# A change to a kernel

A Trainium2 kernel in Tile. Each change is traced through the code before it is run; then its result is given, and at the end why.

## The inputs

From the reference program:

~~~python
D_MODEL = 1024
BATCH = 1
SEQ = 1024
DEPTH = 1
PLE_DIM = 256
N_BRANCH = 4
BRANCH_W = D_MODEL // N_BRANCH
N_IN_BLOCKS = 10
CONV_A_WIDTH = 3
ATT_HEADS = 4
ATT_HEAD_DIM = BRANCH_W // ATT_HEADS
DSW_GROUPS = ((128, 1), (512, 4), (2048, 16))
SGU_CHUNK = 128
SGU_GROUPS = 4
CONF_KERNEL = 31
FFN_HIDDEN = -(-8 * D_MODEL // (3 * 256)) * 256
EPS = 1e-6
kernel_name = 'hybrid_parallel_gated_mixers'
_first_inputs = setup_inputs
_narrow_inputs = setup_inputs
~~~

The reference program's inputs, by name, type and shape:

~~~text
x: float32 [1, 1024, 1024]
p: float32 [1, 1, 1024, 256]
g_mix: float32 [1, 1024]
w_in: float32 [1, 1024, 2560]
conv_a: float32 [1, 3, 256]
sgu_ln_g: float32 [1, 256]
sgu_ln_b: float32 [1, 256]
sgu_w: float32 [1, 4, 128, 128]
sgu_b: float32 [1, 4, 128]
conf_dw: float32 [1, 31, 256]
conf_ln_g: float32 [1, 256]
conf_ln_b: float32 [1, 256]
w_branch: float32 [1, 4, 256, 1024]
w_merge_gate: float32 [1, 4, 1024, 1024]
w_out: float32 [1, 1024, 1024]
g_ffn: float32 [1, 1024]
w_ffn_in: float32 [1, 1024, 5632]
w_ffn_out: float32 [1, 2816, 1024]
g_ple: float32 [1, 1024]
w_ple_gate: float32 [1, 1024, 1024]
w_ple_proj: float32 [1, 256, 1024]
g_final: float32 [1024]
~~~

## The kernel

This version passes the check below.

~~~python
import math
from contextlib import ExitStack
import concourse.bass as bass
import concourse.tile as tile
from concourse import mybir
from concourse._compat import with_exitstack
F32 = mybir.dt.float32
F32R = mybir.dt.float32r
AF = mybir.ActivationFunctionType
ALU = mybir.AluOpType
P = 128
S = 1024
D = 1024
KD = D // P
NB = S // P
HID = 2816
NJ = HID // P
CA = 3
CK = 31
EPS = 1e-6
NEG = 3.0e38
CHUNKS = (2, 4, 4, 4, 4, 4)
V_GMIX, V_GFFN, V_GPLE, V_GFIN = 0, 8, 16, 24
V_CA = 32
V_CK = V_CA + 2 * CA
V_LNG = V_CK + 2 * CK
V_LNB = V_LNG + 2
V_END = V_LNB + 2
@with_exitstack
def mixers_kernel(ctx, tc, xT, pT, vec, mask, sgu_ln, sgu_wT, sgu_b, w_in, w_gate, w_br, w_out,
                  w_fi, w_fo, w_pg, w_pp, outT):
    nc = tc.nc
    const = ctx.enter_context(tc.tile_pool(name="const", bufs=1))
    xp = ctx.enter_context(tc.tile_pool(name="xp", bufs=16))
    wp = ctx.enter_context(tc.tile_pool(name="wp", bufs=2))
    gp = ctx.enter_context(tc.tile_pool(name="gp", bufs=1))
    sm = ctx.enter_context(tc.tile_pool(name="sm", bufs=4))
    psg = ctx.enter_context(tc.tile_pool(name="psg", bufs=3, space=bass.MemoryType.PSUM))
    psa = ctx.enter_context(tc.tile_pool(name="psa", bufs=2, space=bass.MemoryType.PSUM))
    SLOTS = {"T": 5, "sg": 2, "M": 8, "Y0": 4, "Y1": 8, "Y2": 4, "rs": 1}
    def T(name, dt=F32, w=S, tag="T"):
        return gp.tile([P, w], dt, tag=tag, name=name, padded_shape=[P, S], bufs=SLOTS[tag])
    def G(name):
        return psg.tile([P, S], F32, tag="g", name=name)
    def A(name):
        return psa.tile([P, 512], F32, tag="a", name=name)
    vs = const.tile([P, V_END], F32, name="vs")
    nc.sync.dma_start(vs, vec)
    epst = const.tile([P, 1], F32, name="epst")
    nc.vector.memset(epst, EPS)
    onesf = const.tile([P, P], F32, name="onesf")
    nc.vector.memset(onesf, 1.0)
    onesr = const.tile([P, P], F32R, name="onesr")
    nc.vector.tensor_copy(onesr, onesf)
    ident = const.tile([P, P], F32, name="ident")
    nc.gpsimd.affine_select(ident, onesf, pattern=[[-1, P]], compare_op=ALU.is_equal, fill=0.0,
                            base=0, channel_multiplier=1)
    def load_w(name, ap, n=S):
        out = []
        piece = min(n, 512)
        for c in range(0, n, piece):
            raw = wp.tile([P, piece], F32, tag=f"wr{piece}", name=f"{name}r{c}", bufs=2 if piece == 256 else 3)
            nc.sync.dma_start(raw, ap[:, c:c + piece] if len(ap.shape) == 2 else ap)
            hi = wp.tile([P, piece], F32R, tag=f"wh{piece}", name=f"{name}h{c}", bufs=2 if piece == 256 else 3)
            lo = wp.tile([P, piece], F32R, tag=f"wl{piece}", name=f"{name}l{c}", bufs=2 if piece == 256 else 3)
            nc.scalar.copy(hi, raw)
            nc.vector.tensor_sub(lo, raw, hi.bitcast(F32))
            out += [(hi[:, j:j + P], lo[:, j:j + P]) for j in range(0, piece, P)]
        return out
    def mm_k(ps, w, act, first, last, cols=(0, 512)):
        wh, wl = w
        ah, al = act
        n = 512
        for c in cols:
            nc.tensor.matmul(ps[:, c:c + n], wh, ah[:, c:c + n], start=first, stop=False)
        for c in cols:
            nc.tensor.matmul(ps[:, c:c + n], wh, al[:, c:c + n], start=False, stop=False)
        for c in cols:
            nc.tensor.matmul(ps[:, c:c + n], wl, ah[:, c:c + n], start=False, stop=last)
    def gemm(ps, w, acts):
        n = len(acts)
        for k in range(n):
            mm_k(ps, w[k], acts[k], k == 0, k == n - 1)
    class Norm:
        def __init__(self, name, gcol, alloc):
            self.name, self.gcol, self.parts, self.acc, self.alloc = name, gcol, [], None, alloc
        def add(self, k, x):
            g = vs[:, self.gcol + k:self.gcol + k + 1]
            hi, lo = self.alloc(f"{self.name}h{k}", k), self.alloc(f"{self.name}l{k}", k)
            nc.scalar.activation(hi, x, AF.Copy, scale=g)
            nc.vector.scalar_tensor_tensor(lo, x, g, hi.bitcast(F32), ALU.mult, ALU.subtract)
            self.parts.append((hi, lo))
            if self.acc is None:
                self.acc = T(f"{self.name}acc")
                nc.scalar.activation(self.acc, x, AF.Square)
            else:
                sq = T(f"{self.name}sq{k}")
                nc.scalar.activation(sq, x, AF.Square)
                nc.vector.tensor_add(self.acc, self.acc, sq)
        def rstd(self):
            return rsqrt_sum(self.name, self.acc, 1.0 / D, tag="rs")
    def rsqrt_sum(name, acc, scale, w=S, tag="T"):
        hi = T(name + "sh", F32R, w)
        lo = T(name + "sl", F32R, w)
        nc.scalar.copy(hi, acc)
        nc.vector.tensor_sub(lo, acc, hi.bitcast(F32))
        r = T(name + "r", F32, w, tag)
        for c in range(0, w, 512):
            n = min(512, w - c)
            ps = A(name + f"ps{c}")
            nc.tensor.matmul(ps[:, :n], onesr, hi[:, c:c + n], start=True, stop=False)
            nc.tensor.matmul(ps[:, :n], onesr, lo[:, c:c + n], start=False, stop=True)
            nc.scalar.activation(r[:, c:c + n], ps[:, :n], AF.Sqrt, bias=epst, scale=scale)
        nc.vector.reciprocal(r, r)
        return r
    def X(name, k=0):
        return xp.tile([P, S], F32R, tag="x", name=name)
    def Y(name, k):
        return T(name, F32R, S, "Y0" if k < 2 else "Y1" if k < 6 else "Y2")
    n1 = Norm("n1", V_GMIX, X)
    for k in range(KD):
        xt = T(f"x{k}", tag="M")
        nc.sync.dma_start(xt, xT[k * P:(k + 1) * P, :])
        n1.add(k, xt)
    acts = n1.parts
    maskt = T("maskt", tag="M")
    nc.sync.dma_start(maskt, mask)
    def proj_tile(i):
        w = load_w(f"wi{i}", w_in[i])
        ps = G(f"pj{i}")
        gemm(ps, w, acts)
        return ps
    rs = n1.rstd()
    qT, kT, vT = [], [], []
    for ct in range(2):
        for i, lst, nm in ((6 + ct, qT, "q"), (8 + ct, kT, "k")):
            ps = proj_tile(i)
            t = T(f"{nm}{ct}", tag="M")
            if nm == "q":
                nc.vector.scalar_tensor_tensor(t, ps, -(64.0 ** -0.5), rs, ALU.mult, ALU.mult)
            else:
                nc.vector.tensor_mul(t, ps, rs)
            lst.append(t)
    vtok = [T(f"vt{i}", tag="M") for i in range(2)]
    for ct in range(2):
        ps = proj_tile(10 + ct)
        t = T(f"v{ct}")
        nc.vector.tensor_mul(t, ps, rs)
        for half in range(2):
            pa = A(f"vtp{ct}{half}")
            for j in range(4):
                b = half * 4 + j
                nc.tensor.transpose(pa[:, j * P:(j + 1) * P], t[:, b * P:(b + 1) * P], ident)
            nc.scalar.copy(vtok[half].rearrange("p (b c) -> p b c", c=256)[:, :, ct * P:(ct + 1) * P],
                           pa.rearrange("p (b c) -> p b c", c=P))
    yb = [[T(f"yb{ct}{hl}", F32R, S, "Y0") for hl in "hl"] for ct in range(2)]
    prs = [T(f"pr{i}", tag="Y2") for i in range(2)]
    pts = [T(f"pt{i}", tag="Y2") for i in range(2)]
    for b in range(NB):
        L = (b + 1) * P
        osb = sm.tile([P, 256], F32, tag="osb", name=f"osb{b}", bufs=2)
        for h in range(4):
            ct, r0 = h // 2, (h % 2) * 64
            q = qT[ct][r0:r0 + 64, b * P:(b + 1) * P]
            sc = G(f"sc{b}{h}")
            for c in range(0, L, 512):
                n = min(512, L - c)
                nc.tensor.matmul(sc[:, c:c + n], q, kT[ct][r0:r0 + 64, c:c + n], start=True, stop=True)
            pr, pt = prs[h % 2], pts[h % 2]
            nm = sm.tile([P, 1], F32, tag="nm", name=f"nm{b}{h}")
            ls = sm.tile([P, 1], F32, tag="ls", name=f"ls{b}{h}")
            nc.vector.tensor_tensor_reduce(out=pr[:, :L], in0=sc[:, :L], in1=maskt[:, S - L:], scale=1.0,
                                           scalar=NEG, op0=ALU.add, op1=ALU.min, accum_out=nm)
            nc.scalar.activation(pr[:, :L], pr[:, :L], AF.Exp, bias=nm, scale=-1.0, accum_out=ls)
            rl = sm.tile([P, 1], F32, tag="rl", name=f"rl{b}{h}")
            nc.vector.reciprocal(rl, ls)
            for c in range(0, L, 512):
                n = min(512, L - c)
                pa = A(f"ptp{b}{h}{c}")
                for j in range(n // P):
                    nc.tensor.transpose(pa[:, j * P:(j + 1) * P], pr[:, c + j * P:c + (j + 1) * P], ident)
                nc.scalar.copy(pt[:, c:c + n], pa[:, :n])
            po = A(f"po{b}{h}")
            for j in range(b + 1):
                nc.tensor.matmul(po[:, :64], pt[:, j * P:(j + 1) * P],
                                 vtok[j // 4][:, (j % 4) * 256 + h * 64:(j % 4) * 256 + (h + 1) * 64],
                                 start=(j == 0), stop=(j == b))
            nc.vector.tensor_scalar(osb[:, h * 64:(h + 1) * 64], po[:, :64], rl, None, ALU.mult)
        pa = A(f"oT{b}")
        for ct in range(2):
            nc.tensor.transpose(pa[:, ct * P:(ct + 1) * P], osb[:, ct * P:(ct + 1) * P], ident)
        for ct in range(2):
            hi, lo = yb[ct]
            nc.scalar.copy(hi[:, b * P:(b + 1) * P], pa[:, ct * P:(ct + 1) * P])
            nc.vector.tensor_sub(lo[:, b * P:(b + 1) * P], pa[:, ct * P:(ct + 1) * P],
                                 hi[:, b * P:(b + 1) * P].bitcast(F32))
    def parts(name, t, tag):
        if tag == "X":
            hi, lo = X(name + "h"), X(name + "l")
        else:
            hi, lo = T(name + "h", F32R, S, tag), T(name + "l", F32R, S, tag)
        nc.scalar.copy(hi, t)
        nc.vector.tensor_sub(lo, t, hi.bitcast(F32))
        return hi, lo
    def causal_conv(acc, y, col, taps):
        for j in reversed(range(taps)):
            wj = vs[:, col + j:col + j + 1]
            d = taps - 1 - j
            if d == 0:
                nc.vector.tensor_scalar(acc, y, wj, None, ALU.mult)
            else:
                nc.vector.scalar_tensor_tensor(acc[:, d:], y[:, :S - d], wj, acc[:, d:], ALU.mult, ALU.add)
    cv = []
    for ct in range(2):
        ps = proj_tile(18 + ct)
        sg = T(f"cg{ct}")
        nc.vector.tensor_mul(sg, ps, rs)
        nc.scalar.activation(sg, sg, AF.Sigmoid)
        ps = proj_tile(16 + ct)
        y = T(f"cy{ct}", tag="Y1")
        nc.vector.tensor_mul(y, ps, rs)
        nc.vector.tensor_mul(y, y, sg)
        acc = T(f"cacc{ct}", tag="Y1")
        causal_conv(acc, y, V_CK + ct * CK, CK)
        cv.append(acc)
    ya = []
    for ct in range(2):
        ps = proj_tile(2 + ct)
        ac = T(f"ac{ct}", tag="sg")
        nc.vector.tensor_mul(ac, ps, rs)
        ps = proj_tile(4 + ct)
        ax = T(f"ax{ct}", tag="sg")
        nc.vector.tensor_mul(ax, ps, rs)
        nc.vector.tensor_mul(ax, ax, ac)
        causal_conv(ac, ax, V_CA + ct * CA, CA)
        ps = proj_tile(ct)
        nc.vector.tensor_mul(ax, ps, rs)
        nc.vector.tensor_mul(ax, ax, ac)
        ya.append(parts(f"ya{ct}", ax, "Y1"))
    lnb = sm.tile([P, 2, 256], F32, tag="lnb", name="lnb", bufs=1)
    nc.sync.dma_start(lnb, sgu_ln.partition_broadcast(P))
    sgc = T("sgc", F32, 6 * P, "M").rearrange("p (g c) -> p g c", c=P)
    bsg, wst = sgc[:, 0:2, :], sgc[:, 2:6, :]
    for g in range(4):
        nc.sync.dma_start(bsg[(g % 2) * 64:(g % 2) * 64 + 64, g // 2, :], sgu_b[g].partition_broadcast(64))
    nc.sync.dma_start(wst, sgu_wT)
    nc.gpsimd.affine_select(wst, wst, pattern=[[0, 4], [1, P]], compare_op=ALU.is_ge, fill=0.0, base=0,
                            channel_multiplier=-1)
    svt = [T(f"svt{i}", tag="Y1") for i in range(2)]
    for ct in range(2):
        ps = proj_tile(14 + ct)
        t = T(f"sv{ct}")
        nc.vector.tensor_mul(t, ps, rs)
        for half in range(2):
            pa = A(f"svp{ct}{half}")
            for j in range(4):
                b = half * 4 + j
                nc.tensor.transpose(pa[:, j * P:(j + 1) * P], t[:, b * P:(b + 1) * P], ident)
            nc.scalar.copy(svt[half].rearrange("p (b c) -> p b c", c=256)[:, :, ct * P:(ct + 1) * P],
                           pa.rearrange("p (b c) -> p b c", c=P))
    st = sm.tile([P, NB, 6], F32, tag="st", name="st", bufs=1)
    mv = sm.tile([P, NB, 2], F32, tag="mv", name="mv", bufs=1)
    for b in range(NB):
        v = svt[b // 4][:, (b % 4) * 256:(b % 4 + 1) * 256]
        nc.vector.bn_stats(st[:, b, :], v)
        nc.vector.bn_aggr(mv[:, b, :], st[:, b, :])
    sr = sm.tile([P, NB], F32, tag="sr", name="sr", bufs=1)
    nc.scalar.activation(sr, mv[:, :, 1], AF.Sqrt, bias=epst, scale=1.0)
    nc.vector.reciprocal(sr, sr)
    for b in range(NB):
        v = svt[b // 4][:, (b % 4) * 256:(b % 4 + 1) * 256]
        nc.vector.tensor_scalar(v, v, mv[:, b, 0:1], sr[:, b:b + 1], ALU.subtract, ALU.mult)
    for t in svt:
        tv = t.rearrange("p (b c) -> p b c", c=256)
        nc.vector.tensor_mul(tv, tv, lnb[:, 0:1, :].to_broadcast([P, 4, 256]))
        nc.vector.tensor_add(tv, tv, lnb[:, 1:2, :].to_broadcast([P, 4, 256]))
    yc = []
    for ct in range(2):
        ps = proj_tile(12 + ct)
        u = T(f"su{ct}")
        nc.vector.tensor_mul(u, ps, rs)
        mx = G(f"mx{ct}")
        for b in range(NB):
            for g2 in range(2):
                g = 2 * ct + g2
                nc.tensor.matmul(mx[g2 * 64:g2 * 64 + 64, b * P:(b + 1) * P],
                                 svt[b // 4][:, (b % 4) * 256 + g * 64:(b % 4) * 256 + (g + 1) * 64],
                                 wst[:, g, :], start=True, stop=True)
        t = T(f"sy{ct}")
        nc.vector.tensor_add(t.rearrange("p (b c) -> p b c", c=P), mx.rearrange("p (b c) -> p b c", c=P),
                             bsg[:, ct:ct + 1, :].to_broadcast([P, NB, P]))
        nc.vector.tensor_mul(t, t, u)
        yc.append(parts(f"yc{ct}", t, "Y1"))
    mu = G("cmu")
    for c in (0, 512):
        for ct in range(2):
            nc.tensor.matmul(mu[:, c:c + 512], onesf, cv[ct][:, c:c + 512], start=(ct == 0), stop=(ct == 1))
    for ct in range(2):
        nc.vector.scalar_tensor_tensor(cv[ct], mu, -1.0 / 256, cv[ct], ALU.mult, ALU.add)
    sq0, sq1 = T("csq0"), T("csq1")
    nc.scalar.activation(sq0, cv[0], AF.Square)
    nc.scalar.activation(sq1, cv[1], AF.Square)
    nc.vector.tensor_add(sq0, sq0, sq1)
    cr = rsqrt_sum("cln", sq0, 1.0 / 256)
    yd = []
    for ct in range(2):
        nc.vector.tensor_mul(cv[ct], cv[ct], cr)
        t = T(f"cs{ct}")
        nc.scalar.activation(t, cv[ct], AF.Silu, bias=vs[:, V_LNB + ct:V_LNB + ct + 1],
                             scale=vs[:, V_LNG + ct:V_LNG + ct + 1])
        yd.append(parts(f"yd{ct}", t, "Y2"))
    ys = (ya, yb, yc, yd)
    mgs = []
    for m in range(KD):
        mg = T(f"mg{m}", tag="M")
        for n, br in enumerate((0, 2, 1, 3)):
            w = load_w(f"wg{m}{br}", w_gate[br, m])
            ps = G(f"gt{m}{br}")
            gemm(ps, w, acts)
            sg = T(f"sg{m}{br}", tag="sg")
            nc.vector.tensor_mul(sg, ps, rs)
            nc.scalar.activation(sg, sg, AF.Sigmoid)
            pb = G(f"br{m}{br}")
            gemm(pb, load_w(f"wb{m}{br}", w_br[m, :, br * 256:(br + 1) * 256], 256), ys[br])
            if n == 0:
                nc.vector.tensor_mul(mg, sg, pb)
            else:
                nc.vector.tensor_mul(sg, sg, pb)
                nc.vector.tensor_add(mg, mg, sg)
        mgs.append(mg)
    mgs = [parts(f"m{m}", mg, "X") for m, mg in enumerate(mgs)]
    n2 = Norm("n2", V_GFFN, Y)
    x1 = []
    def finish_x(ps, m, norm, res, new=False):
        t = T(f"{norm.name}x{m}", tag="M") if new else res
        nc.vector.tensor_add(t, ps, res)
        norm.add(m, t)
        return t
    for m in range(KD):
        xr = T(f"xr{m}", tag="sg")
        nc.sync.dma_start(xr, xT[m * P:(m + 1) * P, :])
        ps = G(f"wo{m}")
        gemm(ps, load_w(f"wo{m}", w_out[m]), mgs)
        x1.append(finish_x(ps, m, n2, xr, True))
    r2 = n2.rstd()
    n3 = Norm("n3", V_GPLE, Y)
    x2 = []
    j = 0
    for ci, cn in enumerate(CHUNKS):
        fs = []
        k0 = j
        for _ in range(cn):
            pg = G(f"fg{j}")
            gemm(pg, load_w(f"wfg{j}", w_fi[j]), n2.parts)
            t = T(f"ft{j}", tag="sg")
            nc.vector.tensor_mul(t, pg, r2)
            nc.scalar.activation(t, t, AF.Silu)
            pu = G(f"fu{j}")
            gemm(pu, load_w(f"wfu{j}", w_fi[NJ + j]), n2.parts)
            nc.vector.tensor_mul(t, t, pu)
            nc.vector.tensor_mul(t, t, r2)
            fs.append(parts(f"f{j}", t, "X"))
            j += 1
        last = ci == len(CHUNKS) - 1
        per = 4 // cn
        for m0 in range(0, KD, per):
            w = load_w(f"wfo{ci}_{m0}", w_fo[:, m0:m0 + per, k0:k0 + cn, :], 512)
            for mm in range(per):
                m = m0 + mm
                ps = G(f"fo{ci}_{m}")
                gemm(ps, w[mm * cn:(mm + 1) * cn], fs)
                if last:
                    x2.append(finish_x(ps, m, n3, x1[m]))
                else:
                    nc.vector.tensor_add(x1[m], x1[m], ps)
    r3 = n3.rstd()
    def xparts(name, ap):
        t = T(name + "r", tag="sg")
        nc.sync.dma_start(t, ap)
        return parts(name, t, "X")
    pp = [xparts(f"pp{k}", pT[k * P:(k + 1) * P, :]) for k in range(2)]
    wpp = []
    for i in range(2):
        hi, lo = xparts(f"wpp{i}", w_pp[:, i * S:(i + 1) * S])
        wpp += [(hi[:, c:c + P], lo[:, c:c + P]) for c in range(0, S, P)]
    H = S // 2
    for hf in range(2):
        c0 = hf * H
        acc = T(f"oacc{hf}", F32, H)
        for m in range(KD):
            w = load_w(f"wpg{hf}{m}", w_pg[m])
            pg = A(f"pg{hf}{m}")
            po = A(f"pq{hf}{m}")
            for ps, ww, aa in ((pg, w, n3.parts), (po, wpp[2 * m:2 * m + 2], pp)):
                n = len(aa)
                for k in range(n):
                    mm_k(ps, ww[k], [t[:, c0:c0 + H] for t in aa[k]], k == 0, k == n - 1, cols=(0,))
            t = T(f"pt{hf}{m}", F32, H)
            nc.vector.tensor_mul(t, pg, r3[:, c0:c0 + H])
            nc.scalar.activation(t, t, AF.Sigmoid)
            nc.vector.tensor_mul(t, t, po)
            xs = x2[m][:, c0:c0 + H]
            nc.vector.tensor_add(xs, xs, t)
            if m == 0:
                nc.scalar.activation(acc, xs, AF.Square)
            else:
                nc.scalar.activation(t, xs, AF.Square)
                nc.vector.tensor_add(acc, acc, t)
        rf = rsqrt_sum(f"fin{hf}", acc, 1.0 / D, H)
        for m in range(KD):
            xs = x2[m][:, c0:c0 + H]
            nc.vector.scalar_tensor_tensor(xs, xs, vs[:, V_GFIN + m:V_GFIN + m + 1], rf, ALU.mult, ALU.mult)
            (nc.sync if m % 2 else nc.scalar).dma_start(outT[m * P:(m + 1) * P, c0:c0 + H], xs)
def _mask():
    import numpy as np
    i = np.arange(P)[:, None]
    col = np.arange(S)[None, :]
    d = i + P * (NB - 1 - col // P) - col % P
    n = ((d >= 0) & (d <= 128)).astype(np.int64)
    n += (d >= 0) & (d <= 512) & (d % 4 == 0)
    n += (d >= 0) & (d <= 2048) & (d % 16 == 0)
    out = np.full((P, S), NEG, np.float32)
    for c in (1, 2, 3):
        out[n == c] = -math.log(c)
    return out
def _layout(i):
    import numpy as np
    def tiles(w):
        k, m = w.shape
        return np.ascontiguousarray(w.reshape(k // P, P, m // P, P).transpose(2, 1, 0, 3)).reshape(m // P, P, k)
    def cols(v):
        return v.reshape(-1, P).T
    def taps(w):
        return np.concatenate([w[:, c * P:(c + 1) * P].T for c in range(2)], 1)
    a = {k: np.asarray(v) for k, v in i.items()}
    out = {}
    out["xT"] = a["x"][0].T
    out["pT"] = a["p"][0, 0].T
    out["vec"] = np.concatenate([cols(a["g_mix"][0]), cols(a["g_ffn"][0]), cols(a["g_ple"][0]), cols(a["g_final"]),
                                 taps(a["conv_a"][0]), taps(a["conf_dw"][0]),
                                 cols(a["conf_ln_g"][0]), cols(a["conf_ln_b"][0])], 1)
    out["mask"] = _mask()
    out["sgu_ln"] = np.stack([a["sgu_ln_g"][0], a["sgu_ln_b"][0]])
    out["sgu_wT"] = a["sgu_w"][0].transpose(2, 0, 1)
    out["sgu_b"] = a["sgu_b"][0]
    out["w_in"] = tiles(a["w_in"][0])
    out["w_gate"] = np.stack([tiles(w) for w in a["w_merge_gate"][0]])
    wb = a["w_branch"][0].reshape(4, 2, P, KD, P)
    out["w_br"] = wb.transpose(3, 2, 0, 1, 4).reshape(KD, P, S)
    out["w_out"] = tiles(a["w_out"][0])
    out["w_fi"] = tiles(a["w_ffn_in"][0])
    out["w_fo"] = a["w_ffn_out"][0].reshape(NJ, P, KD, P).transpose(1, 2, 0, 3)
    out["w_pg"] = tiles(a["w_ple_gate"][0])
    out["w_pp"] = a["w_ple_proj"][0].reshape(2, P, KD, P).transpose(1, 2, 0, 3).reshape(P, 2 * S)
    return {k: np.ascontiguousarray(v) for k, v in out.items()}
def kernel(**inputs):
    import numpy as np
    import concourse.bacc as bacc
    from concourse.bass_utils import run_bass_kernel_spmd as run
    nc = bacc.Bacc("TRN2", target_bir_lowering=False, num_devices=1, dynamic_dma_scratch_size=1024)
    arrays, args = {}, []
    for name, a in _layout(inputs).items():
        arrays[f"in_{name}"] = a
        args.append(nc.dram_tensor(f"in_{name}", a.shape, mybir.dt.from_np(a.dtype), kind="ExternalInput").ap())
    args.append(nc.dram_tensor("out_0", (D, S), F32, kind="ExternalOutput").ap())
    with tile.TileContext(nc) as tc:
        mixers_kernel(tc, *args)
    r = run(nc, [arrays], core_ids=[0])
    return np.ascontiguousarray(r.results[0]["out_0"].T)[None]
~~~

## The check

Each version is built for the chip and then run in the instruction-level simulator with its race detector on. The run must end, and the outputs must be finite and agree with the reference within bounds. A version can fail by a data race, a semaphore race, a deadlock, NaN or inf, wrong values, a read of memory that it has not written, or a refusal by the build. The simulator fills memory that was never written with NaN and refuses most reads of bytes that still belong to an earlier tile. Tile gives a tile its slot at its first write; tiles of one tag take their slots in the order in which the code first writes them, while other ready work may be reordered; a deadlock over slots is found when the kernel is built.

## Change 1, to the kernel above

~~~diff
--- before.py
+++ after.py
@@ -27,7 +27,7 @@
 V_LNB = V_LNG + 2
 V_END = V_LNB + 2
 @with_exitstack
-def mixers_kernel(ctx, tc, xT, pT, vec, mask, sgu_ln, sgu_wT, sgu_b, w_in, w_gate, w_br, w_out,
+def mixers_kernel(ctx, tc, xT, pT, vec, mask, sgu_ln, sgu_wT, sgu_b, w_in, w_tok, w_gate, w_br, w_out,
                   w_fi, w_fo, w_pg, w_pp, outT):
     nc = tc.nc
     const = ctx.enter_context(tc.tile_pool(name="const", bufs=1))
@@ -35,13 +35,19 @@
     wp = ctx.enter_context(tc.tile_pool(name="wp", bufs=2))
     gp = ctx.enter_context(tc.tile_pool(name="gp", bufs=1))
     sm = ctx.enter_context(tc.tile_pool(name="sm", bufs=4))
-    psg = ctx.enter_context(tc.tile_pool(name="psg", bufs=3, space=bass.MemoryType.PSUM))
+    psg = ctx.enter_context(tc.tile_pool(name="psg", bufs=2, space=bass.MemoryType.PSUM))
     psa = ctx.enter_context(tc.tile_pool(name="psa", bufs=2, space=bass.MemoryType.PSUM))
-    SLOTS = {"T": 5, "sg": 2, "M": 8, "Y0": 4, "Y1": 8, "Y2": 4, "rs": 1}
+    SLOTS = {"T": 4, "sg": 2, "at": 5, "vt": 2, "mk": 1, "sc": 1, "Y0": 4, "YA": 4, "YC": 4, "Y2": 4, "rs": 1}
+    BIG = ("at",) * 5 + ("vt",) * 2 + ("sc",)
     def T(name, dt=F32, w=S, tag="T"):
         return gp.tile([P, w], dt, tag=tag, name=name, padded_shape=[P, S], bufs=SLOTS[tag])
+    def M(name, k):
+        return T(name, tag=BIG[k])
+    turn = {"n": 0, "cycle": ("g", "g", "s")}
     def G(name):
-        return psg.tile([P, S], F32, tag="g", name=name)
+        tag = turn["cycle"][turn["n"] % len(turn["cycle"])]
+        turn["n"] += 1
+        return psg.tile([P, S], F32, tag=tag, name=name, bufs=2 if tag == "g" else 1)
     def A(name):
         return psa.tile([P, 512], F32, tag="a", name=name)
     vs = const.tile([P, V_END], F32, name="vs")
@@ -83,117 +89,199 @@
             mm_k(ps, w[k], acts[k], k == 0, k == n - 1)
     class Norm:
         def __init__(self, name, gcol, alloc):
-            self.name, self.gcol, self.parts, self.acc, self.alloc = name, gcol, [], None, alloc
+            self.name, self.gcol, self.parts, self.sums, self.alloc = name, gcol, [], [], alloc
         def add(self, k, x):
             g = vs[:, self.gcol + k:self.gcol + k + 1]
             hi, lo = self.alloc(f"{self.name}h{k}", k), self.alloc(f"{self.name}l{k}", k)
             nc.scalar.activation(hi, x, AF.Copy, scale=g)
             nc.vector.scalar_tensor_tensor(lo, x, g, hi.bitcast(F32), ALU.mult, ALU.subtract)
             self.parts.append((hi, lo))
-            if self.acc is None:
-                self.acc = T(f"{self.name}acc")
-                nc.scalar.activation(self.acc, x, AF.Square)
+            sq = T(f"{self.name}sq{k}")
+            nc.scalar.activation(sq, x, AF.Square)
+            if k == 0:
+                self.sums = [sq]
+            elif k < KD - 1:
+                nc.vector.tensor_add(self.sums[0], self.sums[0], sq)
             else:
-                sq = T(f"{self.name}sq{k}")
-                nc.scalar.activation(sq, x, AF.Square)
-                nc.vector.tensor_add(self.acc, self.acc, sq)
+                self.sums.append(sq)
         def rstd(self):
-            return rsqrt_sum(self.name, self.acc, 1.0 / D, tag="rs")
-    def rsqrt_sum(name, acc, scale, w=S, tag="T"):
-        hi = T(name + "sh", F32R, w)
-        lo = T(name + "sl", F32R, w)
-        nc.scalar.copy(hi, acc)
-        nc.vector.tensor_sub(lo, acc, hi.bitcast(F32))
+            return rsqrt_sum(self.name, self.sums, 1.0 / D, tag="rs")[0]
+    def rsqrt_sum(name, sums, scale, w=S, tag="T"):
+        nb = w // P
+        ps = A(name + "ss")
+        for b in range(nb):
+            for i, t in enumerate(sums):
+                nc.tensor.matmul(ps[:, b:b + 1], t[:, b * P:(b + 1) * P], onesf[:, 0:1], start=(i == 0),
+                                 stop=(i == len(sums) - 1))
+        sr = sm.tile([P, nb], F32, tag="sr", name=name + "sr", bufs=2, padded_shape=[P, NB])
+        nc.scalar.activation(sr, ps[:, :nb], AF.Sqrt, bias=epst, scale=scale)
+        nc.vector.reciprocal(sr, sr)
+        dg = T(name + "dg", F32, w)
+        nc.vector.tensor_mul(dg.rearrange("p (b c) -> p b c", c=P), ident.unsqueeze(1).to_broadcast([P, nb, P]),
+                             sr.unsqueeze(2).to_broadcast([P, nb, P]))
         r = T(name + "r", F32, w, tag)
         for c in range(0, w, 512):
             n = min(512, w - c)
             ps = A(name + f"ps{c}")
-            nc.tensor.matmul(ps[:, :n], onesr, hi[:, c:c + n], start=True, stop=False)
-            nc.tensor.matmul(ps[:, :n], onesr, lo[:, c:c + n], start=False, stop=True)
-            nc.scalar.activation(r[:, c:c + n], ps[:, :n], AF.Sqrt, bias=epst, scale=scale)
-        nc.vector.reciprocal(r, r)
-        return r
+            for j in range(0, n, P):
+                nc.tensor.matmul(ps[:, j:j + P], onesf, dg[:, c + j:c + j + P], start=True, stop=True)
+            nc.scalar.copy(r[:, c:c + n], ps[:, :n])
+        return r, sr
     def X(name, k=0):
         return xp.tile([P, S], F32R, tag="x", name=name)
     def Y(name, k):
-        return T(name, F32R, S, "Y0" if k < 2 else "Y1" if k < 6 else "Y2")
+        return T(name, F32R, S, ("Y0", "YA", "YC", "Y2")[k // 2])
+    first = (18, 16, 6)
+    ps1 = {i: G(f"pj{i}") for i in first}
+    w1 = {}
+    for n, i in enumerate(first):
+        w1[i] = [T(f"w1{hl}{i}", F32R, S, "Y0" if n < 2 else "YA") for hl in "hl"]
     n1 = Norm("n1", V_GMIX, X)
     for k in range(KD):
-        xt = T(f"x{k}", tag="M")
+        xt = M(f"x{k}", k)
         nc.sync.dma_start(xt, xT[k * P:(k + 1) * P, :])
+        if k % 4 == 0:
+            for i in first:
+                raw = wp.tile([P, 512], F32, tag="wr512", name=f"w1r{i}{k}", bufs=3)
+                nc.sync.dma_start(raw, w_in[i, :, k * P:k * P + 512])
+                hi, lo = (t[:, k * P:k * P + 512] for t in w1[i])
+                nc.scalar.copy(hi, raw)
+                nc.vector.tensor_sub(lo, raw, hi.bitcast(F32))
         n1.add(k, xt)
+        for i in first:
+            mm_k(ps1[i], [t[:, k * P:(k + 1) * P] for t in w1[i]], n1.parts[k], k == 0, k == KD - 1)
     acts = n1.parts
-    maskt = T("maskt", tag="M")
+    turn["cycle"] = ("g",)
+    maskt = T("maskt", tag="mk")
     nc.sync.dma_start(maskt, mask)
     def proj_tile(i):
+        if i in ps1:
+            return ps1[i]
         w = load_w(f"wi{i}", w_in[i])
         ps = G(f"pj{i}")
         gemm(ps, w, acts)
         return ps
-    rs = n1.rstd()
-    qT, kT, vT = [], [], []
-    for ct in range(2):
-        for i, lst, nm in ((6 + ct, qT, "q"), (8 + ct, kT, "k")):
+    rs, rtok = rsqrt_sum("n1", n1.sums, 1.0 / D, tag="rs")
+    rt = sm.tile([P, NB], F32, tag="rt", name="rt", bufs=1)
+    nc.vector.tensor_copy(rt, rtok)
+    def proj_tok(name, w_t, outs):
+        for half in range(2):
+            ps = [G(f"{name}{half}{j}") for j in range(2)]
+            for c in range(4):
+                raw = wp.tile([P, 512], F32, tag="wr512", name=f"{name}r{half}{c}", bufs=3)
+                nc.sync.dma_start(raw, w_t[:, c * 512:(c + 1) * 512])
+                hi = wp.tile([P, 512], F32R, tag="wh512", name=f"{name}h{half}{c}", bufs=3)
+                lo = wp.tile([P, 512], F32R, tag="wl512", name=f"{name}l{half}{c}", bufs=3)
+                nc.scalar.copy(hi, raw)
+                nc.vector.tensor_sub(lo, raw, hi.bitcast(F32))
+                for kk in range(2):
+                    k = 2 * c + kk
+                    wh, wl = hi[:, kk * 256:(kk + 1) * 256], lo[:, kk * 256:(kk + 1) * 256]
+                    for j in range(4):
+                        o = ps[j // 2][:, (j % 2) * 512:(j % 2) * 512 + 256]
+                        b = half * 4 + j
+                        ah, al = (t[:, b * P:(b + 1) * P] for t in acts[k])
+                        nc.tensor.matmul(o, ah, wh, start=(k == 0), stop=False)
+                        nc.tensor.matmul(o, ah, wl, start=False, stop=False)
+                        nc.tensor.matmul(o, al, wh, start=False, stop=(k == KD - 1))
+            for j in range(4):
+                b = half * 4 + j
+                nc.vector.tensor_scalar(outs[b], ps[j // 2][:, (j % 2) * 512:(j % 2) * 512 + 256], rt[:, b:b + 1],
+                                        None, ALU.mult)
+    def conv_tap(acc, y, col, taps, j):
+        wj = vs[:, col + j:col + j + 1]
+        d = taps - 1 - j
+        if d == 0:
+            nc.vector.tensor_scalar(acc, y, wj, None, ALU.mult)
+        else:
+            nc.vector.scalar_tensor_tensor(acc[:, d:], y[:, :S - d], wj, acc[:, d:], ALU.mult, ALU.add)
+    cv, cy = [], []
+    def conf_gate(ct):
+        ps = proj_tile(18 + ct)
+        sg = T(f"cg{ct}")
+        nc.vector.tensor_mul(sg, ps, rs)
+        nc.scalar.activation(sg, sg, AF.Sigmoid)
+        ps = proj_tile(16 + ct)
+        y = T(f"cy{ct}", tag="YC")
+        nc.vector.tensor_mul(y, ps, rs)
+        nc.vector.tensor_mul(y, y, sg)
+        cy.append(y)
+        acc = T(f"cacc{ct}", tag="YC")
+        conv_tap(acc, y, V_CK + ct * CK, CK, CK - 1)
+        cv.append(acc)
+    vtok = [T(f"vt{i}", tag="vt") for i in range(2)]
+    def qk(ct):
+        qs, kd = [], []
+        kl = None
+        for nm, i in (("q", 6 + ct), ("k", 8 + ct)):
             ps = proj_tile(i)
-            t = T(f"{nm}{ct}", tag="M")
+            t = T(f"{nm}{ct}")
             if nm == "q":
                 nc.vector.scalar_tensor_tensor(t, ps, -(64.0 ** -0.5), rs, ALU.mult, ALU.mult)
+                for h in range(2):
+                    a, b = slice(h * 64, h * 64 + 64), slice(64 - h * 64, 128 - h * 64)
+                    d = T(f"qs{ct}{h}", F32R, S, "at")
+                    nc.scalar.copy(d[a, :], t[a, :])
+                    nc.vector.tensor_sub(d[b, :], t[a, :], d[a, :].bitcast(F32))
+                    qs.append(d)
             else:
                 nc.vector.tensor_mul(t, ps, rs)
-            lst.append(t)
-    vtok = [T(f"vt{i}", tag="M") for i in range(2)]
-    for ct in range(2):
-        ps = proj_tile(10 + ct)
-        t = T(f"v{ct}")
-        nc.vector.tensor_mul(t, ps, rs)
-        for half in range(2):
-            pa = A(f"vtp{ct}{half}")
-            for j in range(4):
-                b = half * 4 + j
-                nc.tensor.transpose(pa[:, j * P:(j + 1) * P], t[:, b * P:(b + 1) * P], ident)
-            nc.scalar.copy(vtok[half].rearrange("p (b c) -> p b c", c=256)[:, :, ct * P:(ct + 1) * P],
-                           pa.rearrange("p (b c) -> p b c", c=P))
+                kl = T(f"kl{ct}", F32R, S, "at")
+                for h in range(2):
+                    a, b = slice(h * 64, h * 64 + 64), slice(64 - h * 64, 128 - h * 64)
+                    d = T(f"kd{ct}{h}", F32R, S, "at")
+                    nc.scalar.copy(d[a, :], t[a, :])
+                    nc.scalar.copy(d[b, :], t[a, :])
+                    nc.vector.tensor_sub(kl[a, :], t[a, :], d[a, :].bitcast(F32))
+                    kd.append(d)
+        return qs, kd, kl
     yb = [[T(f"yb{ct}{hl}", F32R, S, "Y0") for hl in "hl"] for ct in range(2)]
     prs = [T(f"pr{i}", tag="Y2") for i in range(2)]
     pts = [T(f"pt{i}", tag="Y2") for i in range(2)]
-    for b in range(NB):
-        L = (b + 1) * P
-        osb = sm.tile([P, 256], F32, tag="osb", name=f"osb{b}", bufs=2)
-        for h in range(4):
-            ct, r0 = h // 2, (h % 2) * 64
-            q = qT[ct][r0:r0 + 64, b * P:(b + 1) * P]
-            sc = G(f"sc{b}{h}")
-            for c in range(0, L, 512):
-                n = min(512, L - c)
-                nc.tensor.matmul(sc[:, c:c + n], q, kT[ct][r0:r0 + 64, c:c + n], start=True, stop=True)
-            pr, pt = prs[h % 2], pts[h % 2]
-            nm = sm.tile([P, 1], F32, tag="nm", name=f"nm{b}{h}")
-            ls = sm.tile([P, 1], F32, tag="ls", name=f"ls{b}{h}")
-            nc.vector.tensor_tensor_reduce(out=pr[:, :L], in0=sc[:, :L], in1=maskt[:, S - L:], scale=1.0,
-                                           scalar=NEG, op0=ALU.add, op1=ALU.min, accum_out=nm)
-            nc.scalar.activation(pr[:, :L], pr[:, :L], AF.Exp, bias=nm, scale=-1.0, accum_out=ls)
-            rl = sm.tile([P, 1], F32, tag="rl", name=f"rl{b}{h}")
-            nc.vector.reciprocal(rl, ls)
-            for c in range(0, L, 512):
-                n = min(512, L - c)
-                pa = A(f"ptp{b}{h}{c}")
-                for j in range(n // P):
-                    nc.tensor.transpose(pa[:, j * P:(j + 1) * P], pr[:, c + j * P:c + (j + 1) * P], ident)
-                nc.scalar.copy(pt[:, c:c + n], pa[:, :n])
-            po = A(f"po{b}{h}")
-            for j in range(b + 1):
-                nc.tensor.matmul(po[:, :64], pt[:, j * P:(j + 1) * P],
-                                 vtok[j // 4][:, (j % 4) * 256 + h * 64:(j % 4) * 256 + (h + 1) * 64],
-                                 start=(j == 0), stop=(j == b))
-            nc.vector.tensor_scalar(osb[:, h * 64:(h + 1) * 64], po[:, :64], rl, None, ALU.mult)
-        pa = A(f"oT{b}")
-        for ct in range(2):
-            nc.tensor.transpose(pa[:, ct * P:(ct + 1) * P], osb[:, ct * P:(ct + 1) * P], ident)
-        for ct in range(2):
-            hi, lo = yb[ct]
-            nc.scalar.copy(hi[:, b * P:(b + 1) * P], pa[:, ct * P:(ct + 1) * P])
-            nc.vector.tensor_sub(lo[:, b * P:(b + 1) * P], pa[:, ct * P:(ct + 1) * P],
-                                 hi[:, b * P:(b + 1) * P].bitcast(F32))
+    def attend(ct, qs, kd, kl):
+        for b in range(NB):
+            L = (b + 1) * P
+            osb = sm.tile([P, P], F32, tag="osb", name=f"osb{ct}{b}", bufs=2)
+            for h in range(2):
+                a = slice(h * 64, h * 64 + 64)
+                sc = psg.tile([P, S], F32, tag="s", name=f"sc{ct}{b}{h}", bufs=1)
+                q = qs[h][:, b * P:(b + 1) * P]
+                for c in range(0, L, 512):
+                    n = min(512, L - c)
+                    nc.tensor.matmul(sc[:, c:c + n], q, kd[h][:, c:c + n], start=True, stop=False)
+                    nc.tensor.matmul(sc[:, c:c + n], q[a, :], kl[a, c:c + n], start=False, stop=True)
+                pr, pt = prs[h], pts[h]
+                nm = sm.tile([P, 1], F32, tag="nm", name=f"nm{ct}{b}{h}")
+                ls = sm.tile([P, 1], F32, tag="ls", name=f"ls{ct}{b}{h}")
+                nc.vector.tensor_tensor_reduce(out=pr[:, :L], in0=sc[:, :L], in1=maskt[:, S - L:], scale=1.0,
+                                               scalar=NEG, op0=ALU.add, op1=ALU.min, accum_out=nm)
+                nc.scalar.activation(pr[:, :L], pr[:, :L], AF.Exp, bias=nm, scale=-1.0, accum_out=ls)
+                rl = sm.tile([P, 1], F32, tag="rl", name=f"rl{ct}{b}{h}")
+                nc.vector.reciprocal(rl, ls)
+                for c in range(0, L, 512):
+                    n = min(512, L - c)
+                    pa = A(f"ptp{ct}{b}{h}{c}")
+                    for j in range(n // P):
+                        nc.tensor.transpose(pa[:, j * P:(j + 1) * P], pr[:, c + j * P:c + (j + 1) * P], ident)
+                    nc.scalar.copy(pt[:, c:c + n], pa[:, :n])
+                po = A(f"po{ct}{b}{h}")
+                hc = ct * P + h * 64
+                for j in range(b + 1):
+                    nc.tensor.matmul(po[:, :64], pt[:, j * P:(j + 1) * P],
+                                     vtok[j // 4][:, (j % 4) * 256 + hc:(j % 4) * 256 + hc + 64],
+                                     start=(j == 0), stop=(j == b))
+                nc.vector.tensor_scalar(osb[:, h * 64:(h + 1) * 64], po[:, :64], rl, None, ALU.mult)
+            pa = A(f"oT{ct}{b}")
+            nc.tensor.transpose(pa[:, :P], osb, ident)
+            hi, lo = (t[:, b * P:(b + 1) * P] for t in yb[ct])
+            nc.scalar.copy(hi, pa[:, :P])
+            nc.vector.tensor_sub(lo, pa[:, :P], hi.bitcast(F32))
+    conf_gate(0)
+    at0 = qk(0)
+    proj_tok("vp", w_tok[0], [vtok[b // 4][:, (b % 4) * 256:(b % 4 + 1) * 256] for b in range(NB)])
+    conf_gate(1)
+    attend(0, *at0)
+    attend(1, *qk(1))
     def parts(name, t, tag):
         if tag == "X":
             hi, lo = X(name + "h"), X(name + "l")
@@ -202,69 +290,39 @@
         nc.scalar.copy(hi, t)
         nc.vector.tensor_sub(lo, t, hi.bitcast(F32))
         return hi, lo
-    def causal_conv(acc, y, col, taps):
-        for j in reversed(range(taps)):
-            wj = vs[:, col + j:col + j + 1]
-            d = taps - 1 - j
-            if d == 0:
-                nc.vector.tensor_scalar(acc, y, wj, None, ALU.mult)
-            else:
-                nc.vector.scalar_tensor_tensor(acc[:, d:], y[:, :S - d], wj, acc[:, d:], ALU.mult, ALU.add)
-    cv = []
-    for ct in range(2):
-        ps = proj_tile(18 + ct)
-        sg = T(f"cg{ct}")
-        nc.vector.tensor_mul(sg, ps, rs)
-        nc.scalar.activation(sg, sg, AF.Sigmoid)
-        ps = proj_tile(16 + ct)
-        y = T(f"cy{ct}", tag="Y1")
-        nc.vector.tensor_mul(y, ps, rs)
-        nc.vector.tensor_mul(y, y, sg)
-        acc = T(f"cacc{ct}", tag="Y1")
-        causal_conv(acc, y, V_CK + ct * CK, CK)
-        cv.append(acc)
     ya = []
     for ct in range(2):
         ps = proj_tile(2 + ct)
-        ac = T(f"ac{ct}", tag="sg")
+        ac = T(f"ac{ct}")
         nc.vector.tensor_mul(ac, ps, rs)
         ps = proj_tile(4 + ct)
-        ax = T(f"ax{ct}", tag="sg")
+        ax = T(f"ax{ct}")
         nc.vector.tensor_mul(ax, ps, rs)
         nc.vector.tensor_mul(ax, ax, ac)
-        causal_conv(ac, ax, V_CA + ct * CA, CA)
+        for j in reversed(range(CA)):
+            conv_tap(ac, ax, V_CA + ct * CA, CA, j)
         ps = proj_tile(ct)
         nc.vector.tensor_mul(ax, ps, rs)
         nc.vector.tensor_mul(ax, ax, ac)
-        ya.append(parts(f"ya{ct}", ax, "Y1"))
+        ya.append(parts(f"ya{ct}", ax, "YA"))
     lnb = sm.tile([P, 2, 256], F32, tag="lnb", name="lnb", bufs=1)
     nc.sync.dma_start(lnb, sgu_ln.partition_broadcast(P))
-    sgc = T("sgc", F32, 6 * P, "M").rearrange("p (g c) -> p g c", c=P)
+    sgc = T("sgc", F32, 6 * P, "sc").rearrange("p (g c) -> p g c", c=P)
     bsg, wst = sgc[:, 0:2, :], sgc[:, 2:6, :]
     for g in range(4):
         nc.sync.dma_start(bsg[(g % 2) * 64:(g % 2) * 64 + 64, g // 2, :], sgu_b[g].partition_broadcast(64))
     nc.sync.dma_start(wst, sgu_wT)
     nc.gpsimd.affine_select(wst, wst, pattern=[[0, 4], [1, P]], compare_op=ALU.is_ge, fill=0.0, base=0,
                             channel_multiplier=-1)
-    svt = [T(f"svt{i}", tag="Y1") for i in range(2)]
-    for ct in range(2):
-        ps = proj_tile(14 + ct)
-        t = T(f"sv{ct}")
-        nc.vector.tensor_mul(t, ps, rs)
-        for half in range(2):
-            pa = A(f"svp{ct}{half}")
-            for j in range(4):
-                b = half * 4 + j
-                nc.tensor.transpose(pa[:, j * P:(j + 1) * P], t[:, b * P:(b + 1) * P], ident)
-            nc.scalar.copy(svt[half].rearrange("p (b c) -> p b c", c=256)[:, :, ct * P:(ct + 1) * P],
-                           pa.rearrange("p (b c) -> p b c", c=P))
+    svt = [T(f"svt{i}", tag="sg") for i in range(2)]
+    proj_tok("sp", w_tok[1], [svt[b // 4][:, (b % 4) * 256:(b % 4 + 1) * 256] for b in range(NB)])
     st = sm.tile([P, NB, 6], F32, tag="st", name="st", bufs=1)
     mv = sm.tile([P, NB, 2], F32, tag="mv", name="mv", bufs=1)
     for b in range(NB):
         v = svt[b // 4][:, (b % 4) * 256:(b % 4 + 1) * 256]
         nc.vector.bn_stats(st[:, b, :], v)
         nc.vector.bn_aggr(mv[:, b, :], st[:, b, :])
-    sr = sm.tile([P, NB], F32, tag="sr", name="sr", bufs=1)
+    sr = sm.tile([P, NB], F32, tag="svr", name="svr", bufs=1)
     nc.scalar.activation(sr, mv[:, :, 1], AF.Sqrt, bias=epst, scale=1.0)
     nc.vector.reciprocal(sr, sr)
     for b in range(NB):
@@ -279,40 +337,45 @@
         ps = proj_tile(12 + ct)
         u = T(f"su{ct}")
         nc.vector.tensor_mul(u, ps, rs)
-        mx = G(f"mx{ct}")
-        for b in range(NB):
-            for g2 in range(2):
-                g = 2 * ct + g2
-                nc.tensor.matmul(mx[g2 * 64:g2 * 64 + 64, b * P:(b + 1) * P],
-                                 svt[b // 4][:, (b % 4) * 256 + g * 64:(b % 4) * 256 + (g + 1) * 64],
-                                 wst[:, g, :], start=True, stop=True)
         t = T(f"sy{ct}")
-        nc.vector.tensor_add(t.rearrange("p (b c) -> p b c", c=P), mx.rearrange("p (b c) -> p b c", c=P),
-                             bsg[:, ct:ct + 1, :].to_broadcast([P, NB, P]))
+        for half in range(2):
+            mx = A(f"mx{ct}{half}")
+            for j in range(4):
+                for g2 in range(2):
+                    g = 2 * ct + g2
+                    nc.tensor.matmul(mx[g2 * 64:g2 * 64 + 64, j * P:(j + 1) * P],
+                                     svt[half][:, j * 256 + g * 64:j * 256 + (g + 1) * 64],
+                                     wst[:, g, :], start=True, stop=True)
+            nc.vector.tensor_add(t[:, half * 512:(half + 1) * 512].rearrange("p (b c) -> p b c", c=P),
+                                 mx.rearrange("p (b c) -> p b c", c=P),
+                                 bsg[:, ct:ct + 1, :].to_broadcast([P, 4, P]))
         nc.vector.tensor_mul(t, t, u)
-        yc.append(parts(f"yc{ct}", t, "Y1"))
-    mu = G("cmu")
+        yc.append(parts(f"yc{ct}", t, "YC"))
+    for ct in range(2):
+        for j in reversed(range(CK - 1)):
+            conv_tap(cv[ct], cy[ct], V_CK + ct * CK, CK, j)
     for c in (0, 512):
+        mu = A(f"cmu{c}")
         for ct in range(2):
-            nc.tensor.matmul(mu[:, c:c + 512], onesf, cv[ct][:, c:c + 512], start=(ct == 0), stop=(ct == 1))
-    for ct in range(2):
-        nc.vector.scalar_tensor_tensor(cv[ct], mu, -1.0 / 256, cv[ct], ALU.mult, ALU.add)
+            nc.tensor.matmul(mu, onesf, cv[ct][:, c:c + 512], start=(ct == 0), stop=(ct == 1))
+        for ct in range(2):
+            y = cv[ct][:, c:c + 512]
+            nc.vector.scalar_tensor_tensor(y, mu, -1.0 / 256, y, ALU.mult, ALU.add)
     sq0, sq1 = T("csq0"), T("csq1")
     nc.scalar.activation(sq0, cv[0], AF.Square)
     nc.scalar.activation(sq1, cv[1], AF.Square)
-    nc.vector.tensor_add(sq0, sq0, sq1)
-    cr = rsqrt_sum("cln", sq0, 1.0 / 256)
+    cr = rsqrt_sum("cln", [sq0, sq1], 1.0 / 256)[0]
     yd = []
     for ct in range(2):
         nc.vector.tensor_mul(cv[ct], cv[ct], cr)
-        t = T(f"cs{ct}")
-        nc.scalar.activation(t, cv[ct], AF.Silu, bias=vs[:, V_LNB + ct:V_LNB + ct + 1],
+        nc.scalar.activation(cv[ct], cv[ct], AF.Silu, bias=vs[:, V_LNB + ct:V_LNB + ct + 1],
                              scale=vs[:, V_LNG + ct:V_LNG + ct + 1])
-        yd.append(parts(f"yd{ct}", t, "Y2"))
+        yd.append(parts(f"yd{ct}", cv[ct], "Y2"))
     ys = (ya, yb, yc, yd)
+    turn["cycle"] = ("g", "g", "s")
     mgs = []
     for m in range(KD):
-        mg = T(f"mg{m}", tag="M")
+        mg = M(f"mg{m}", m)
         for n, br in enumerate((0, 2, 1, 3)):
             w = load_w(f"wg{m}{br}", w_gate[br, m])
             ps = G(f"gt{m}{br}")
@@ -332,7 +395,7 @@
     n2 = Norm("n2", V_GFFN, Y)
     x1 = []
     def finish_x(ps, m, norm, res, new=False):
-        t = T(f"{norm.name}x{m}", tag="M") if new else res
+        t = M(f"{norm.name}x{m}", m) if new else res
         nc.vector.tensor_add(t, ps, res)
         norm.add(m, t)
         return t
@@ -386,27 +449,27 @@
     H = S // 2
     for hf in range(2):
         c0 = hf * H
-        acc = T(f"oacc{hf}", F32, H)
+        sums = []
         for m in range(KD):
             w = load_w(f"wpg{hf}{m}", w_pg[m])
-            pg = A(f"pg{hf}{m}")
-            po = A(f"pq{hf}{m}")
-            for ps, ww, aa in ((pg, w, n3.parts), (po, wpp[2 * m:2 * m + 2], pp)):
+            pg = G(f"pg{hf}{m}")
+            for c, ww, aa in ((512, wpp[2 * m:2 * m + 2], pp), (0, w, n3.parts)):
                 n = len(aa)
                 for k in range(n):
-                    mm_k(ps, ww[k], [t[:, c0:c0 + H] for t in aa[k]], k == 0, k == n - 1, cols=(0,))
+                    mm_k(pg[:, c:c + H], ww[k], [t[:, c0:c0 + H] for t in aa[k]], k == 0, k == n - 1, cols=(0,))
             t = T(f"pt{hf}{m}", F32, H)
-            nc.vector.tensor_mul(t, pg, r3[:, c0:c0 + H])
+            nc.vector.tensor_mul(t, pg[:, :H], r3[:, c0:c0 + H])
             nc.scalar.activation(t, t, AF.Sigmoid)
-            nc.vector.tensor_mul(t, t, po)
+            nc.vector.tensor_mul(t, t, pg[:, 512:512 + H])
             xs = x2[m][:, c0:c0 + H]
             nc.vector.tensor_add(xs, xs, t)
-            if m == 0:
-                nc.scalar.activation(acc, xs, AF.Square)
+            sq = T(f"osq{hf}{m}", F32, H, "sg") if m in (0, KD - 1) else t
+            nc.scalar.activation(sq, xs, AF.Square)
+            if m in (0, KD - 1):
+                sums.append(sq)
             else:
-                nc.scalar.activation(t, xs, AF.Square)
-                nc.vector.tensor_add(acc, acc, t)
-        rf = rsqrt_sum(f"fin{hf}", acc, 1.0 / D, H)
+                nc.vector.tensor_add(sums[0], sums[0], sq)
+        rf = rsqrt_sum(f"fin{hf}", sums, 1.0 / D, H)[0]
         for m in range(KD):
             xs = x2[m][:, c0:c0 + H]
             nc.vector.scalar_tensor_tensor(xs, xs, vs[:, V_GFIN + m:V_GFIN + m + 1], rf, ALU.mult, ALU.mult)
@@ -444,6 +507,9 @@
     out["sgu_wT"] = a["sgu_w"][0].transpose(2, 0, 1)
     out["sgu_b"] = a["sgu_b"][0]
     out["w_in"] = tiles(a["w_in"][0])
+    out["w_tok"] = np.stack([np.ascontiguousarray(
+        a["w_in"][0][:, c:c + 256].reshape(KD, P, 256).transpose(1, 0, 2)).reshape(P, KD * 256)
+        for c in (10 * P, 14 * P)])
     out["w_gate"] = np.stack([tiles(w) for w in a["w_merge_gate"][0]])
     wb = a["w_branch"][0].reshape(4, 2, P, KD, P)
     out["w_br"] = wb.transpose(3, 2, 0, 1, 4).reshape(KD, P, S)
~~~

### Trace

1. The diff, in order.
- The signature gains `w_tok`. `psg` becomes 2 "g" tiles plus 1 "s" tile. `SLOTS` is re-split, with `M` and `turn`.
- `Norm` keeps `sums`. `rsqrt_sum` takes a list, sums into tokens-on-partitions, then spreads through `dg`.
- Projections 18, 16 and 6 are interleaved with the loading of x, weights in "Y0"/"YA".
- `proj_tok` replaces projection plus transposes for v and sv. The convolution is split into `conv_tap`; `qk` builds F32R pieces; `attend` runs per `ct`.
- `ac`/`ax` move to "T", `svt` to "sg", `mx` and `cmu` to "a"; 30 conformer taps move after `yc`; Silu runs in place.
- The tail uses one `G` tile for both products, with `osq` in "sg". `_layout` adds `w_tok`.

2. Space. "gp" before: 5+2+8+4+8+4+1 = 32 slots. After: 4+2+5+2+1+1+4+4+4+4+1 = 32.
Bytes per partition: gp 131072, xp 65536, wp 18432+6144, const about 1956. The old sm is 2048 (osb) + 2048 (lnb) + about 670, so the old sum is about 227900. The limit is 229376 less the scratch.
The new sm halves osb (−1024) and adds one more `sr`, `rt` and `svr` (about +96). The total falls.
PSUM: 2×2 ("g") + 2 ("s") + 2×1 ("a") = 8 banks, exactly full.

3. First phase. `G` yields pj18→g, pj16→g, pj6→s. At k=0 each `i` loads `w_in[i, :, 0:512]`; at k=4 it loads 512:1024. At k=3 the matmul reads columns 384:512, already written; at k=7, 896:1024.
x0–x4 take "at", x5 and x6 "vt", x7 "sc", so every x has a slot. "Y0" holds w1 of 18 and 16 (4), "YA" w1 of 6 (2).
Each PSUM group covers two banks, and `start` is issued once per bank at k=0.

4. `rsqrt_sum`. `t[:, b*P:(b+1)*P]` is stationary and `onesf[:, 0:1]` moving, so column b holds the sum over features for token p.
Could a `start` at b=1 spoil column 0? The PSUM page of the Trainium skill says `first_mm` clears bits and not data; column 0's group has already stopped, so its value stays.
For `Norm`, sums[0] holds k=0..6 and sums[1] k=7; all eight are counted.
`dg[p,b,c] = ident[p,c]*sr[p,b]`, and ones times that gives r[q, b·128+c] = sr[c,b], which is correct. With w=512, nb=4 and the tile slice is 512 wide, so shapes match.
"T" slots: sq0, sq7, dg, with r in "rs": at most 4.

5. `proj_tok`. Four accumulators, in columns 0:256 and 512:768 of two "g" tiles, so each has its own bank. Interleaved open groups therefore never share a zero region.
For c=0, k=0,1; for c=3, k=6,7. The layout puts block k at columns k·256, matching `kk*256` inside piece c.
Output is token rows by 256 channels, scaled by `rt[:, b:b+1]`, with token p of block b. Column starts 10·P and 14·P are the old tiles 10–11 and 14–15. `rt` is copied out of the rotating `sr` before use.

6. `qk`. For head h, rows a of `qs` hold the rounded q and rows b its remainder; `kd` holds rounded k in both halves; `kl[a]` holds the k remainder.
The first matmul gives qhi·khi + qlo·khi, the second adds qhi·klo. Only lo·lo is lost, which is negligible.
Is `tensor_sub(d[b, :], t[a, :], d[a, :]...)` legal with output on another half? Both SBUF inputs start at the same partition, so the hang condition on the VectorE page (inputs in different quadrants) is not met. Starts are 0 or 64. The ScalarE copy across halves has a like shape; the Trainium skill states no prohibition, though that alone does not prove it. What supports it is that operands each carry their own start address.
Every row is written: `qs` a and b, `kd` a and b, `kl` for both h.
"at" use: qs0, qs1, kd0, kl, kd1 = 5 of 5; `qk(1)` is evaluated after `attend(0)` and waits for those slots.

7. Row tiles in `sc`. A 128-row matmul and a 64-row one write the same bank. Could they run together as different row tiles? They share row groups 0–63 or 64–127, so they are not disjoint tiles, and matmuls complete in program order. The 512-column pieces land in separate banks.

8. "YC" order. Four slots: cy0, cacc0, cy1, cacc1. `parts(f"yc{ct}", t, "YC")` is written in the code before `conv_tap(cv[ct], cy[ct], ...)` for the 30 taps. Does yc0h wait on work queued behind it?
The taps need only cy and cacc, already placed, and no yc. They may be scheduled ahead while yc is blocked. After the taps, cy0 and cy1 free slots for yc0h and yc0l.
yc1 needs cacc0 and cacc1, freed after the yd parts. That chain needs cmu and cln tiles in "a" and "T", plus "Y2".

9. Following those tags with yc wholly blocked. "T" order: su0, sy0, su1, sy1, csq0, csq1, clndg, clnr. su0 and su1 free after their multiplies. Held: sy0, sy1, csq0, csq1 = 4. The `ss` matmuls read csq0/csq1 and free them; clndg and clnr then fit.
"a": mx00..mx11 drain into sy0/sy1, then cmu0, cmu512, clnss, clnps0 and clnps512, none needing yc. "Y2" is free of prs/pts after attention. So yd completes, cacc frees, and yc1 proceeds. No cycle.
The passing code has a matching wait: its "Y1" was full with cacc, ya and svt when yc0 was due. The order is thus one that the scheduler already resolves.

10. Other tags. "YA": ya needs 4, with w1 of 6 long dead. "sg": svt0, svt1 free after the mx matmuls, before the gates need them. "sc": x7, sgc, mg7, n2x7 in sequence. "Y0": yb replaces w1. n2 parts use two pairs per tag, 4 each, after ys is dead.
The deferred taps start with d=1, after d=0 wrote all of acc, so nothing unwritten is read; `y[:, :S-d]` stays in bounds.

11. Merge and tail. Cycle g, g, s: each gate/branch pair uses two of three tiles and frees both. In the tail `pg` columns 0:512 and 512:1024 are two banks, with `mm_k` on the subview at column 0. osq0 and osq7 fill "sg"; the middle squares reuse `t`. hf=1 waits until `ss` has read them.
`args` follow dict order, `w_in`, `w_tok`, `w_gate`, matching the signature.

12. Weighing. No certain fault is found. The riskiest new access is the yc write into full "YC", closed by the taps and the cmu–yd chain needing no yc tile. Next are the half-shifted writes in `qk`, closed by inputs on one quadrant. The remaining doubt is `unsqueeze` and the slot scheduler. The forecast is a pass.

Verdict before the run: it passes the check (chance of passing: 83 in 100).

### Result

The version passed the check.

## Why change 1 passed

A near version deadlocked:

~~~text
DeadlockException: Deadlock detected!
Tile yc1h_2701 (needed by I-2703, InstTensorCopy from kernel.py::280) is waiting for a slot of tag 'YC' of pool 'gp' (bufs=4); all of that tag's slots are held by cy0_385, cy1_845, yc0h_2612, yc0l_2613.
Tile wb10h0_3238 (needed by I-3240, InstTensorCopy from kernel.py::72) is waiting for a slot of tag 'wh256' of pool 'wp' (bufs=2); all of that tag's slots are held by wb02h0_2982, wb03h0_3152.
Tile wb11r0_3405 (needed by I-3406, InstDMACopy from kernel.py::69) is waiting for a slot of tag 'wr256' of pool 'wp' (bufs=2); all of that tag's slots are held by wb10r0_3236, wb12r0_3320.
[cut]
~~~

From that version to this one:

~~~diff
--- before.py
+++ after.py
@@ -189,4 +189,11 @@
                 nc.vector.tensor_scalar(outs[b], ps[j // 2][:, (j % 2) * 512:(j % 2) * 512 + 256], rt[:, b:b + 1],
                                         None, ALU.mult)
+    def conv_tap(acc, y, col, taps, j):
+        wj = vs[:, col + j:col + j + 1]
+        d = taps - 1 - j
+        if d == 0:
+            nc.vector.tensor_scalar(acc, y, wj, None, ALU.mult)
+        else:
+            nc.vector.scalar_tensor_tensor(acc[:, d:], y[:, :S - d], wj, acc[:, d:], ALU.mult, ALU.add)
     cv, cy = [], []
     def conf_gate(ct):
@@ -200,4 +207,7 @@
         nc.vector.tensor_mul(y, y, sg)
         cy.append(y)
+        acc = T(f"cacc{ct}", tag="YC")
+        conv_tap(acc, y, V_CK + ct * CK, CK, CK - 1)
+        cv.append(acc)
     vtok = [T(f"vt{i}", tag="vt") for i in range(2)]
     def qk(ct):
@@ -281,12 +291,4 @@
         nc.vector.tensor_sub(lo, t, hi.bitcast(F32))
         return hi, lo
-    def causal_conv(acc, y, col, taps):
-        for j in reversed(range(taps)):
-            wj = vs[:, col + j:col + j + 1]
-            d = taps - 1 - j
-            if d == 0:
-                nc.vector.tensor_scalar(acc, y, wj, None, ALU.mult)
-            else:
-                nc.vector.scalar_tensor_tensor(acc[:, d:], y[:, :S - d], wj, acc[:, d:], ALU.mult, ALU.add)
     ya = []
     for ct in range(2):
@@ -298,5 +300,6 @@
         nc.vector.tensor_mul(ax, ps, rs)
         nc.vector.tensor_mul(ax, ax, ac)
-        causal_conv(ac, ax, V_CA + ct * CA, CA)
+        for j in reversed(range(CA)):
+            conv_tap(ac, ax, V_CA + ct * CA, CA, j)
         ps = proj_tile(ct)
         nc.vector.tensor_mul(ax, ps, rs)
@@ -350,7 +353,6 @@
         yc.append(parts(f"yc{ct}", t, "YC"))
     for ct in range(2):
-        acc = T(f"cacc{ct}", tag="YC")
-        causal_conv(acc, cy[ct], V_CK + ct * CK, CK)
-        cv.append(acc)
+        for j in reversed(range(CK - 1)):
+            conv_tap(cv[ct], cy[ct], V_CK + ct * CK, CK, j)
     for c in (0, 512):
         mu = A(f"cmu{c}")
~~~

The tag "YC" has 4 slots, given in code order of first write. The near version took them as `cy0`, `cy1`, `yc0h`, `yc0l`, the four holders its message lists, with `yc1h` next and the accumulators after it. Its `acc = T(f"cacc{ct}", tag="YC")` stood after the `yc` loop. Only the convolution reads `cy0` and `cy1` to their end, and its output `cacc0` could not be placed before `yc1h`. `yc1h` thus waited for slots that only later tiles of its own tag could free. The waits on `wb10h0` and `wb11r0` are likely consequences: the holders `wb02h0` and `wb03h0` belong to branches 2 and 3, which need yc and yd.

Here `conf_gate` takes the slot at once and writes it with `conv_tap(acc, y, V_CK + ct * CK, CK, CK - 1)`, the d=0 tap. The four holders become `cy0`, `cacc0`, `cy1`, `cacc1`. The remaining 30 taps per `ct` write in place and need no new slot, so they run while `yc0h` waits. The two `cy` tiles then free slots for `yc0h` and `yc0l`, and the two `cacc` tiles, after the yd parts, free those for `yc1h` and `yc1l`. The rule is Tile's slot order as the check states it, confirmed by the message.

The trace in hindsight. The forecast was right. Step 8 decided it: the taps "need only cy and cacc, already placed, and no yc", and step 9 followed the yd chain through "T", "a" and "Y2" without needing a yc tile. The four-slot count, the 32-slot sums, 8 banks and the first deferred d=1 recount correctly. Step 6 rested partly on inference for the half-shifted ScalarE copies. Step 9 inferred scheduler behaviour from the earlier "Y1" wait; its count of 2 cacc, 4 ya and 2 svt holds. The result settles, for the build and simulator, the doubts over `unsqueeze`, the half-shifted writes and the slot scheduler; it settles nothing about the chip.

To carry over. When work that frees a tag's slots is moved after other tiles of that tag, list the first writes in code order against the slot count, and check that the freeing work needs no slot queued behind a waiting tile. Giving an accumulator its slot early by a first write removes that need.
